# Two-layer network with mLSTM, windowed attention, conditioned norms and gated convolutional FFN

A Trainium2 kernel in Tile, and a series of changes to it. Each change is traced through the code, then its result is given.

The kernel runs two layers over 768 tokens packed as two sequences: an mLSTM mixer, then windowed attention, each followed by a feed-forward block with a short convolution and a gate. Most weight products split both fp32 operands into high and low float32r parts and sum three matmuls in PSUM. Scalar and vector engines evacuate PSUM and split tiles, the pool engine multiplies by the feed-forward gate, while the modulation vectors are computed by generators that `self.step` advances between other work. On-chip tiles come from tagged pools such as `slab` (six slots), `raw` (five), `nt` (eight) and `pa` (four). Data dependences order the engines, and a tile takes its slot at its first write, in written order within a tag.

## The inputs

The reference program's inputs, by name, type and shape:

~~~text
x_prompt: float32 [1, 256, 1024]
x_sample: float32 [1, 512, 1024]
c_prompt: float32 [1, 1024]
c_sample: float32 [1, 1024]
adaln_w: float32 [2, 1024, 6144]
adaln_b: float32 [2, 6144]
norm_g: float32 [2, 2, 1024]
mlstm_w_in: float32 [1, 1024, 4112]
mlstm_b_gate: float32 [1, 16]
mlstm_head_g: float32 [1, 4, 256]
mlstm_w_out: float32 [1, 1024, 1024]
attn_w_in: float32 [1, 1024, 1536]
attn_sink: float32 [1, 16]
attn_w_out: float32 [1, 1024, 1024]
rel_bias: float32 [32, 16]
ffn_w_up: float32 [2, 1024, 5632]
ffn_conv_w: float32 [2, 3, 5632]
ffn_conv_b: float32 [2, 5632]
ffn_w_down: float32 [2, 2816, 1024]
final_g: float32 [1024]
~~~

## The kernel

This version passes the check below. Parts that the changes do not touch are left out, as marked.

~~~python
from contextlib import ExitStack, contextmanager
import numpy as np
import concourse.bacc as bacc
import concourse.bass as bass
import concourse.tile as tile
from concourse import mybir
from concourse.bass_utils import run_bass_kernel_spmd
F32 = mybir.dt.float32
R = mybir.dt.float32r
AF = mybir.ActivationFunctionType
ALU = mybir.AluOpType
P = 128
D = 1024
KC = D // P
T = 768
SEQS = ((256, 768), (0, 256))
SAMPLE, PROMPT = (256, 768, 0), (0, 256, 1)
RANGES = ((256, 512, 0), (512, 768, 0), PROMPT)
H = T // 2
HALVES = ((0, H, None), (H, T, None))
GAP = 4
TG = T + GAP
DEPTH = 2
FF = 2816
FC = FF // P
NPART = FC // 2
EPS = 1e-6
LAG = 3
GROUP = 3
AHEAD = 6
HELD = float("inf")
BIG = 1.0e30
WINDOW = 128
NG = 0
AB = NG + 32
CW = AB + 96
CB = CW + 264
HG = CB + 88
FG = HG + 8
SK = FG + 8
BG = SK + 16
CT = BG + 2
NCST = CT + 16
ID = 0
MF = ID + P
MB = MF + P
OH = MB + P
NKC = OH + 512
U_MIN = 0
U_MOUT = 16
U_AIN = 20
U_AOUT = 26
U_FFN = 30
N_UNITS = U_FFN + DEPTH * NPART * 3
PAIRED = (0, 4, 1, 5, 2, 6, 3, 7)
def col(t):
    return t + (GAP if t >= 256 else 0)
def pieces(c0, c1):
    return [(max(c0, s0), min(c1, s1), q) for q, (s0, s1) in enumerate(SEQS) if max(c0, s0) < min(c1, s1)]
class Norm:
    def __init__(self, net, xt, rng, apply, on_pe=2, last=False, adds=None):
        self.net, self.xt, self.rng, self.apply = net, xt, rng, apply
        self.adds = adds or net.nc.gpsimd
        self.n = rng[1] - rng[0]
        self.sums = []
        self.on_pe = on_pe
        self.last = last
    def x(self, c):
        return self.xt[c // 4][:, c % 4, self.rng[0] : self.rng[1]]
# ... lines 70 to 79 left out
    def stages(self):
# ... lines 81 to 87 left out
        r = net.nt.tile([P, nb], F32, tag="nr", name=net.nm("nr"), bufs=3)
# ... lines 89 to 99 left out
    def run(self):
        for c in range(KC):
            self.square(c)
        for _ in self.stages():
            pass
class Net:
    def __init__(self, tc, ctx, io):
        self.tc, self.nc, self.io = tc, tc.nc, io
        pool = lambda n, **k: ctx.enter_context(tc.tile_pool(name=n, bufs=1, **k))
        self.cp = pool("consts")
        self.hp = pool("acts")
        self.stg = pool("stage")
        self.big = pool("big")
        self.nt = pool("normtmp")
        self.psp = pool("psum", space=bass.MemoryType.PSUM)
        self.dp = pool("scratch", space=bass.MemoryType.DRAM)
        self.turn = 0
        self.n = 0
        self.fill = iter(())
        self.pend = []
    def start(self, rng, gen):
        self.pend.append([next(gen), rng, gen])
    def tick(self, us):
        for p in list(self.pend):
            if p[0] is not HELD:
                p[0] -= us
            if p[0] <= 0:
                p[0] = next(p[2], None)
                if p[0] is None:
                    self.pend.remove(p)
    def advance(self, rng, until=None):
        for p in list(self.pend):
            while p[1] == rng and p[0] != until:
                p[0] = next(p[2], None)
                if p[0] is None:
                    self.pend.remove(p)
                if until is None:
                    break
    def take(self, rng):
        (p,) = [p for p in self.pend if p[1] == rng]
        self.pend.remove(p)
        return p[2]
    def ready(self, rng):
        for p in list(self.pend):
            if p[1][0] < rng[1] and rng[0] < p[1][1]:
                for _ in p[2]:
                    pass
                self.pend.remove(p)
    def nm(self, s):
        self.n += 1
        return f"{s}_{self.n}"
    @contextmanager
    def banks(self, fixed):
        with self.tc.tile_pool(name="ps", bufs=1, space=bass.MemoryType.PSUM) as self.pb:
            self.bank = [self.pb.tile([P, 512], F32, name=self.nm("ps")) for _ in range(4)] if fixed else None
            yield
    def ps(self):
        if self.bank is None:
            return self.pb.tile([P, 512], F32, tag="ps", name=self.nm("ps"), bufs=4)
        self.turn += 1
        return self.bank[self.turn % 4]
    def pa(self):
        return self.psp.tile([P, 512], F32, tag="pa", name=self.nm("pa"), bufs=4)
    def slab(self, shape, dt=F32):
        return self.big.tile(shape, dt, tag="slab", name=self.nm("slab"), bufs=6)
    def tmp(self, shape, dt=F32):
        return self.nt.tile(shape, dt, tag="nt", name=self.nm("nt"), bufs=8)
    def cst(self, col, n=1):
        return self.cstt[:, col : col + n]
    def mm(self, out, lhsT, rhs, start, stop):
        self.nc.tensor.matmul(out, lhsT, rhs, start=start, stop=stop)
    def fp_copy_split(self, hi, lo, src, scale=None):
        nc = self.nc
        if scale is None:
            nc.scalar.copy(hi, src)
            return nc.vector.tensor_tensor(lo, src, hi.bitcast(F32), ALU.subtract)
        else:
            nc.scalar.activation(hi, src, AF.Copy, scale=scale)
            return nc.vector.scalar_tensor_tensor(lo, src, scale, hi.bitcast(F32), ALU.mult, ALU.subtract)
    def raw(self, src):
        t = self.stg.tile([P, 1024], F32, tag="raw", name=self.nm("raw"), bufs=5)
        self.nc.sync.dma_start(t, src)
        return t
    def load(self, u, h):
        return self.raw(self.io["w"][u, :, h * 1024 : (h + 1) * 1024])
    def split(self, src):
        hi = self.stg.tile([P, 1024], R, tag="whi", name=self.nm("whi"), bufs=3)
        lo = self.stg.tile([P, 1024], R, tag="wlo", name=self.nm("wlo"), bufs=3)
        self.fp_copy_split(hi, lo, src)
        return hi, lo
    def halves(self, u):
        for h in range(2):
            yield h, self.split(self.load(u, h))
    def step(self, gen, n=1):
        for _ in range(n):
            next(gen, None)
    def gemmT(self, w, q, act=None):
        for o in self.gemmT_steps(w, q, act):
            pass
        self.tick((5.2, 2.6)[q])
        return o
    def gemmT_steps(self, w, q, act=None):
        s0, s1 = SEQS[q]
        wh, wl = (t.rearrange("p (k m) -> p k m", k=KC) for t in w)
        ps = self.ps()
        o = ps[:, : s1 - s0]
        for k in range(KC):
            if act is None:
                ah, al = self.hh[:, k, s0:s1], self.hl[:, k, s0:s1]
            else:
                ah, al = act(k, s0, s1)
            self.mm(o, wh[:, k], ah, k == 0, False)
            self.mm(o, wh[:, k], al, False, False)
            self.mm(o, wl[:, k], ah, False, k == KC - 1)
            yield o
    def window(self, items):
        bank = {}
        for rng in RANGES:
# ... lines 218 to 220 left out
            for i, (w, consume) in enumerate(items):
# ... lines 222 to 231 left out
                if c1 == s1:
                    consume(q, bank[i, q][:, : s1 - s0])
    def gemmN(self, u, evac):
        ws = []
        for _, (hi, lo) in self.halves(u):
            ws.append((hi.rearrange("p (k m) -> p k m", k=4), lo.rearrange("p (k m) -> p k m", k=4)))
        for t in range(T // P):
            ps = self.ps()
            o = ps[:, :256]
            for k in range(KC):
                wh, wl = ws[k // 4]
                ah, al = self.hh[:, k, t * P : (t + 1) * P], self.hl[:, k, t * P : (t + 1) * P]
                self.mm(o, ah, wh[:, k % 4], k == 0, False)
                self.mm(o, al, wh[:, k % 4], False, False)
                self.mm(o, ah, wl[:, k % 4], False, k == KC - 1)
            evac(t, o)
    def setup(self):
        nc, io, cp = self.nc, self.io, self.cp
        self.cstt = cp.tile([P, NCST], F32, name="cstt")
        nc.sync.dma_start(self.cstt, io["cst"])
        self.kct = cp.tile([P, 3 * P], F32, name="kct")
        nc.sync.dma_start(self.kct[:, :P], io["kc"][:, :P])
        self.ident = self.kct[:, ID : ID + P]
        self.ones = cp.tile([P, P], F32, name="ones")
        nc.vector.memset(self.ones, 1.0)
        self.inv = cp.tile([P, 2], F32, name="inv")
        nc.vector.memset(self.inv, 1.0 / D)
        self.mhalf = cp.tile([P, 8], F32, name="mhalf")
        nc.vector.memset(self.mhalf, -0.5)
        self.silc = cp.tile([P, KC, 32], F32, name="silc")
# ... lines 262 to 265 left out
        self.mod = [cp.tile([P, 48, 2], F32, name=f"mod{l}") for l in range(DEPTH)]
        self.gain = [[cp.tile([P, KC, 2], F32, name=f"gain{l}{i}") for i in range(2)] for l in range(DEPTH)]
        self.zh = self.hp.tile([P, 4, 4, H], R, name="zh")
        self.zl = self.hp.tile([P, 4, 4, H], R, name="zl")
        flat = lambda z: z.rearrange("p a b c -> p (a b c)").rearrange("p (k t) -> p k t", k=KC)
        self.hh, self.hl = flat(self.zh), flat(self.zl)
    def load_x(self, src, ranges=RANGES, xt=None):
        xt = xt or [self.slab([P, 4, T]) for _ in range(2)]
        for c0, c1, _ in ranges:
            for i in range(2):
                self.nc.sync.dma_start(xt[i][:, :, c0:c1], src[:, 4 * i : 4 * i + 4, c0:c1])
        return xt
    def save_x(self, xt, dst, rng):
        c0, c1, _ = rng
        for i in range(2):
            self.nc.sync.dma_start(dst[:, 4 * i : 4 * i + 4, c0:c1], xt[i][:, :, c0:c1])
    def adaln(self, l, th):
        nc = self.nc
        hold = None
        def fetch(i):
            nonlocal hold
            k, h = divmod(i, 2)
            c0 = th * 2048 + h * 1024
            src = self.io["adaln_w"][l, k * P : (k + 1) * P, c0 : c0 + 1024]
            if k < 2:
                return self.raw(src)
            z = (i - 4) % 3
            if z == 0:
                hold = self.slab([P, 3, 1024])
            nc.sync.dma_start(hold[:, z], src)
            return hold[:, z]
# ... lines 297 to 307 left out
        sb = self.stg.tile([P, 2, 256], F32, tag="raw", name=self.nm("sb"), bufs=5)
# ... lines 309 to 321 left out
        if th == 0:
            for s in range(2):
                nc.vector.scalar_tensor_tensor(
# ... lines 325 to 328 left out
                    ALU.add,
                    ALU.mult,
                )
        yield
    def adaln_g(self, l, grp):
        nc = self.nc
        fetch = lambda k: self.raw(
            self.io["adaln_w"][l, k * P : (k + 1) * P, grp * 1024 : (grp + 1) * 1024]
        )
        part = fetch(0)
        yield
        ps = self.ps()
        for k in range(KC):
            cur = part
            if k < KC - 1:
                part = fetch(k + 1)
            for g in range(4):
                r0 = 32 * g
                self.mm(
                    ps[r0 : r0 + 32, :256], self.silc[:, k, :], cur[:, g * 256 : (g + 1) * 256], k == 0, k == KC - 1
                )
            if k < KC - 1:
                yield
        sb = self.stg.tile([P, 2, P], F32, tag="raw", name=self.nm("sb"), bufs=5)
        nc.vector.tensor_copy(sb[:, 0], ps[:, :P])
        nc.scalar.copy(sb[:, 1], ps[:, P : 2 * P])
        pt = self.ps()[:, : 2 * P]
        for b in range(2):
            nc.tensor.transpose(pt[:, b * P : (b + 1) * P], sb[:, b], self.ident)
        src = pt.rearrange("p (b g s) -> p g b s", b=2, g=4)
        dst = self.mod[l][:, grp * 8 : (grp + 1) * 8, :].rearrange("p (g b) s -> p g b s", g=4)
# ... lines 360 to 362 left out
        i = {1: 0, 4: 1}.get(grp)
        if i is not None:
            for s in range(2):
                nc.vector.scalar_tensor_tensor(
                    self.gain[l][i][:, :, s], self.mod[l][:, grp * 8 : (grp + 1) * 8, s], 1.0,
                    self.cst(NG + (2 * l + i) * 8, 8), ALU.add, ALU.mult,
                )
        yield
    def adaln_v(self, l, pool):
# ... lines 372 to 376 left out
        )
        raw = fetch(*rows[0])
        yield
        for grp, k in rows:
            if k == 0:
                acc = pool.tile([P, 2, 1024], F32, tag="ada", name=self.nm("ada"), bufs=1)
            row = raw
            if (grp, k) != rows[-1]:
                raw = fetch(*rows[grp * KC + k + 1])
            for s in range(2):
                w = self.silc[:, k, s : s + 1]
                if k == 0:
                    nc.vector.tensor_scalar(acc[:, s], row, w, None, ALU.mult)
                else:
                    stt(acc[:, s], row, w, acc[:, s], ALU.mult, ALU.add)
            if k < KC - 1:
                yield
                continue
            ps = self.ps()
            for s in range(2):
                for b in range(2):
                    r0 = 32 * (2 * s + b)
                    self.mm(ps[r0 : r0 + 32, :], self.ones[:, :32], acc[:, s, b * 512 : (b + 1) * 512], True, True)
            sb = self.stg.tile([P, 2, 256], F32, tag="raw", name=self.nm("sb"), bufs=5)
            sb = [sb[:, z] for z in range(2)]
            nc.vector.tensor_copy(sb[0], ps[:, :256])
            nc.scalar.copy(sb[1], ps[:, 256:])
            pt = self.ps()
            for t in range(4):
                nc.tensor.transpose(
                    pt[:, t * P : (t + 1) * P], sb[t // 2][:, (t % 2) * P : (t % 2 + 1) * P], self.ident
                )
            src = pt.rearrange("p (t g s) -> p g t s", t=4, g=4)[:, :, :, 0]
# ... lines 410 to 413 left out
            i = {1: 0, 4: 1}.get(grp)
            if i is not None:
                for s in range(2):
                    stt(
# ... lines 418 to 434 left out
    def scaled(self, x, pr, rng):
        for c in range(KC):
            self.nc.vector.tensor_tensor(x(c), x(c), pr, ALU.mult)
        return ()
    def modulate(self, xt, rng, l, i):
        c0, c1, q = rng
        for c in range(KC):
            x = xt[c // 4][:, c % 4, c0:c1]
            self.nc.vector.tensor_scalar(
                x, x, self.gain[l][i][:, c, q : q + 1], self.mod[l][:, 24 * i + c, q : q + 1], ALU.mult, ALU.add
            )
            self.fp_copy_split(self.hh[:, c, c0:c1], self.hl[:, c, c0:c1], x)
# ... lines 447 to 459 left out
    def resid(self, xt, o, l, gc, c, rng):
        c0, c1, q = rng
        x = xt[c // 4][:, c % 4, c0:c1]
        self.nc.vector.scalar_tensor_tensor(x, o, self.mod[l][:, gc + c, q : q + 1], x, ALU.mult, ALU.add)
    def out_proj(self, u0, act, xt, l, apply):
        def tiles():
            kept = []
# ... lines 467 to 478 left out
        for i, (z, c, w) in enumerate(tiles()):
# ... lines 480 to 488 left out
            if i % KC == KC - 1:
                self.start(HALVES[z], norms[z].stages())
    def product(self, o, w, act, c0, c1):
        wh, wl = (t.rearrange("p (k m) -> p k m", k=KC) for t in w)
        for k in range(KC):
            if act is None:
                ah, al = self.hh[:, k, c0:c1], self.hl[:, k, c0:c1]
            else:
                ah, al = act(k, c0, c1)
            self.mm(o, wh[:, k], ah, k == 0, False)
            self.mm(o, wh[:, k], al, False, False)
            self.mm(o, wl[:, k], ah, False, k == KC - 1)
    def mlstm(self, pool, gw, xt):
        nc, io = self.nc, self.io
        T6 = T // P
        G = 36
        A = self.slab([P, 4, T])
        B = self.slab([P, 4, T])
# ... lines 507 to 509 left out
        def gates(q, o):
            s0, s1 = SEQS[q]
            nc.scalar.activation(gi[:, s0:s1], o[0:G], AF.Identity, bias=self.cstt[0:G, BG : BG + 1])
            nc.scalar.activation(gf[:, s0:s1], o[64 : 64 + G], AF.Identity, bias=self.cstt[0:G, BG + 1 : BG + 2])
        def keep(t, i, c):
            def evac(q, o):
                s0, s1 = SEQS[q]
                self.fp_copy_split(t[:, 0, c, s0:s1], t[:, 1, c, s0:s1], o, (1.0 / 16.0, None)[i])
            return evac
# ... lines 519 to 543 left out
        md = self.dp.tile([G, T], F32, name="mrows")
        nc.sync.dma_start(md, M)
        aT = pool.tile([P, T6, G], F32, name="aT")
        eT = pool.tile([P, T6, G], F32, name="eT")
        def columns(src, dst):
            pt = self.pa()[:, : T6 * G]
            for t in range(T6):
                nc.tensor.transpose(pt[:, t * G : (t + 1) * G], src[:, t * P : (t + 1) * P], self.ident[0:G, 0:G])
            nc.vector.tensor_copy(dst, pt.rearrange("p (t g) -> p t g", g=G))
        hsT = [self.slab([P, 4, T]) for _ in range(2)]
        for h in range(4):
# ... lines 555 to 579 left out
            qt, kt = qk
            def values():
                v = self.slab([P, 2, T6, 258], R)
                nc.vector.memset(v[:, 0, :, 256:258].bitcast(F32), 1.0)
                nc.vector.memset(v[:, 1, :, 256:258].bitcast(F32), 0.0)
                def evac(t, o):
                    self.fp_copy_split(v[:, 0, t, :256], v[:, 1, t, :256], o)
                    if t % 2 == 0:
                        self.step(self.fill)
                    elif h:
                        self.step(self.fillp)
                self.gemmN(U_MIN + 3 * h + 2, evac)
                return v
# ... lines 593 to 596 left out
            for q, (s0, s1) in enumerate(SEQS):
                n = (s1 - s0) // P
                for j in range(n):
                    kj = s0 // P + j
                    ks = slice(kj * P, (kj + 1) * P)
                    S = self.pa()[:, : s1 - s0]
# ... lines 603 to 608 left out
                    E = pool.tile([P, 640], F32, tag="E", name=self.nm("E"), bufs=2)
# ... lines 610 to 618 left out
                    nc.vector.tensor_tensor(E[:, :nb], S[:, :nb], E[:, :nb], ALU.mult)
                    nc.vector.tensor_tensor(E[:, nb:w], S[:, j * P :], E[:, nb:w], ALU.mult)
                    if q == 0:
                        t = [pool.tile([P, 640], R, tag="PT", name=self.nm("PT"), bufs=8) for _ in range(2)]
                        self.fp_copy_split(t[0][:, :w], t[1][:, :w], E[:, :w])
                        pts[q, j, 0] = [x[:, nb:w] for x in t]
                        pts[q, j, 1] = [x[:, :nb] for x in t]
                    else:
                        for d, cols in ((0, slice(nb, w)), (1, slice(0, nb))):
                            m = cols.stop - cols.start
                            pts[q, j, d] = [self.tmp([P, m], R) for _ in range(2)]
                            self.fp_copy_split(*pts[q, j, d], E[:, cols])
            if h:
                v = values()
            if h == 0:
                nc.vector.tensor_tensor(F, F, M, ALU.add)
                nc.scalar.activation(F, F, AF.Exp, scale=-1.0)
                columns(F, eT)
            ss = pool.tile([P, T6], F32, tag="ss", name=self.nm("ss"), bufs=2)
            for q, (s0, s1) in enumerate(SEQS):
                n = (s1 - s0) // P
                self.step(self.fillp, 2)
                hq = []
                for i in range(n):
                    ti = s0 // P + i
                    hs = pool.tile([P, 256], F32, tag="hs", name=self.nm("hs"), bufs=4)
                    hq.append(hs)
                    dn = pool.tile([P, 2], F32, tag="dn", name=self.nm("dn"), bufs=4)
                    out = []
                    for d in range(2):
                        o = self.pa()[:, :258]
                        js = range(0, i + 1) if d == 0 else range(i, n)
                        for j in js:
                            ph, pl = pts[q, j, d]
                            c0 = (i - j) * P if d == 0 else i * P
                            tj = s0 // P + j
                            self.mm(o, ph[:, c0 : c0 + P], v[:, 0, tj], j == js[0], False)
# ... lines 656 to 664 left out
                    sq = pool.tile([P, 256], F32, tag="sq", name=self.nm("sq"), bufs=1)
# ... lines 666 to 683 left out
        for u in range(4):
            for c, w in self.halves(U_MIN + 12 + u):
                ch = 2 * u + c
                for q, (s0, s1) in enumerate(SEQS):
                    o = self.gemmT(w, q)
                    self.step(self.fill)
                    sg = pool.tile([P, s1 - s0], F32, tag="E", name=self.nm("sg"), bufs=2)
# ... lines 691 to 694 left out
    def swa(self, pool):
        nc, io = self.nc, self.io
        oh = pool.tile([33, 512], F32, tag="t", name="oh", bufs=4)
        nc.sync.dma_start(oh, io["kc"][0:33, OH : OH + 512])
        rb = pool.tile([33, 16], F32, name="rb")
        nc.vector.memset(rb[32:33], 1.0)
        nc.sync.dma_start(rb[0:32], io["rel_bias"])
        def halves2(o, hh, ll, p0):
            src = o[p0 : p0 + 64]
            for b in (p0, 64 - p0):
                nc.scalar.copy(hh[b : b + 64], src)
            for b in (p0, 64 - p0):
                nc.vector.tensor_tensor(ll[b : b + 64], src, hh[p0 : p0 + 64].bitcast(F32), ALU.subtract)
        kk = [self.slab([P, 2, 2, T], R) for _ in range(2)]
        def keys(c):
            def evac(q, o):
                s0, s1 = SEQS[q]
                for e in range(2):
                    halves2(o, kk[c][:, e, 0, s0:s1], kk[c][:, e, 1, s0:s1], 64 * e)
            return evac
        qts = [None] * 4
        def queries(u, c):
            if c == 0:
                qts[u] = self.slab([P, 4, T], R)
            qt = qts[u]
            def evac(q, o):
                s0, s1 = SEQS[q]
                for e in range(2):
                    src = o[64 * e : 64 * e + 64]
                    hi = qt[64 * e : 64 * e + 64, 2 * c + e, s0:s1]
                    lo = qt[64 - 64 * e : 128 - 64 * e, 2 * c + e, s0:s1]
                    nc.scalar.activation(hi, src, AF.Copy, scale=0.125)
                    nc.vector.scalar_tensor_tensor(lo, src, 0.125, hi.bitcast(F32), ALU.mult, ALU.subtract)
            return evac
        items = [(w, keys(c)) for c, w in self.halves(U_AIN)]
        rest = self.halves(U_AIN + 2)
        items.append((next(rest)[1], queries(0, 0)))
        self.window(items)
        pb = self.pa()[0:16]
        self.mm(pb, rb, oh, True, True)
        bs = pool.tile([16, 512], F32, tag="t", name="bs", bufs=4)
        nc.scalar.copy(bs, pb)
        bd = self.dp.tile([16, 512], F32, name="brow")
        nc.sync.dma_start(bd, bs)
        v = pool.tile([P, T // P, 256], F32, name="vn")
        self.gemmN(U_AIN + 1, lambda t, o: nc.scalar.copy(v[:, t], o))
        att = [self.slab([P, 4, T]) for _ in range(2)]
        def weights():
            yield next(rest)[1]
            for u in range(1, 4):
                for _, w in self.halves(U_AIN + 2 + u):
                    yield w
        def project():
            ws = weights()
            nxt = next(ws)
            for j in range(1, 8):
                w, nxt = nxt, next(ws, None)
                evac = queries(j // 2, j % 2)
                for q in range(2):
                    for o in self.gemmT_steps(w, q):
                        yield
                    evac(q, o)
        def pack(c):
            for s0, s1 in SEQS:
                self.fp_copy_split(self.hh[:, c, s0:s1], self.hl[:, c, s0:s1], att[c // 4][:, c % 4, s0:s1])
        class Block:
            pass
        blocks = []
        for j in range(8):
            for q, (s0, s1) in enumerate(SEQS):
# ... lines 765 to 774 left out
        def scores(b):
            j, kv = b.j, b.j // 2
            if j not in bias:
                bias[j] = []
                for e in range(2):
                    bt = pool.tile([P, 384], F32, tag="bt", name=self.nm("bt"), bufs=3)
                    row = bd[2 * j + e : 2 * j + e + 1]
                    nc.sync.dma_start(
                        bt, bass.AP(tensor=row.tensor, offset=row.offset, ap=[[1, P], [1, 384]])
                    )
                    bias[j].append(bt)
            co = (b.lo - b.i + 1) * P
            k0 = b.s0 + b.lo * P
            q0 = b.s0 + b.i * P
            K = b.K
            b.t = t = pool.tile([P, 2, 384], F32, tag="t", name=self.nm("t"), bufs=4)
            st = pool.tile([P, 8], F32, tag="st", name=self.nm("st"), bufs=6)
            rm, mx, sm, rd = (st[:, 2 * z : 2 * z + 2] for z in range(4))
            for e in range(2):
                S = self.pa()[:, :K]
                qb = qts[j // 2][:, 2 * (j % 2) + e, q0 : q0 + P]
                for z in range(2):
                    self.mm(S, qb, kk[kv // 2][:, kv % 2, z, k0 : k0 + K], z == 0, z == 1)
                nc.vector.tensor_tensor_reduce(
                    out=t[:, e, :K], in0=S, in1=bias[j][e][:, 384 - co - K : 384 - co][:, ::-1], op0=ALU.add, op1=ALU.max,
                    scale=1.0, scalar=-BIG, accum_out=rm[:, e : e + 1],
                )
            sk = self.cst(SK + 2 * j, 2)
            nc.vector.tensor_tensor(mx, rm, sk, ALU.max)
            nc.vector.tensor_tensor(rd, sk, mx, ALU.subtract)
            nc.vector.tensor_scalar(mx, mx, -1.0, None, ALU.mult)
            for e in range(2):
                nc.scalar.activation(
                    t[:, e, :K], t[:, e, :K], AF.Exp, bias=mx[:, e : e + 1], accum_out=sm[:, e : e + 1]
                )
            nc.scalar.activation(rd, rd, AF.Exp)
            nc.vector.tensor_tensor(rd, rd, sm, ALU.add)
            nc.vector.reciprocal(rd, rd)
            for e in range(2):
                nc.gpsimd.tensor_scalar(t[:, e, :K], t[:, e, :K], rd[:, e : e + 1], 1.0, ALU.mult, ALU.mult)
        def flip(b):
            b.pt = pool.tile([P, 2, 384], F32, tag="pt", name=self.nm("pt"), bufs=5)
            for e in range(2):
                pp = self.pa()[:, : b.K]
                for kb in range(b.nk):
                    ks = slice(kb * P, (kb + 1) * P)
                    nc.tensor.transpose(pp[:, ks], b.t[:, e, ks], self.ident)
                if e:
                    nc.vector.tensor_copy(b.pt[:, e, : b.K], pp)
                else:
                    nc.scalar.copy(b.pt[:, e, : b.K], pp)
        def values(b):
            j, kv = b.j, b.j // 2
            if b.i == 0:
                po[j, b.q] = self.ps()
            o = po[j, b.q]
            for kb in range(b.nk):
                for e in range(2):
                    self.mm(
                        o[64 * e : 64 * e + 64, b.i * P : (b.i + 1) * P],
                        v[:, b.s0 // P + b.lo + kb, kv * 64 : (kv + 1) * 64],
                        b.pt[:, e, kb * P : (kb + 1) * P],
                        kb == 0,
                        kb == b.nk - 1,
                    )
            if b.i == b.n - 1:
                nc.scalar.copy(att[j // 4][:, j % 4, b.s0 : b.s1], o[:, : b.s1 - b.s0])
        fill = project()
        nb = len(blocks)
        packed = done = 0
        with self.tc.manual_schedule(engines={mybir.EngineType.PE}):
            for x in range(nb + LAG + 1):
                while done < min(113, AHEAD + (x + 1) * (113 - AHEAD) // 40):
                    next(fill, None)
                    done += 1
                if x < nb:
                    scores(blocks[x])
                if LAG <= x < nb + LAG:
                    flip(blocks[x - LAG])
                if x > LAG and (x - LAG) % GROUP == 0:
                    for b in blocks[x - LAG - GROUP : x - LAG]:
                        values(b)
                    if x >= 36 and b.i == b.n - 1 and b.q == 1:
                        while packed <= b.j:
                            pack(packed)
                            packed += 1
        return None
    B11, B21, T2, T3, T1, T4, B22 = range(7)
    def quarter(self, i):
        y = lambda z: z.rearrange("p j k t -> p (j k) t")
        if i < 2:
            return [[y(z)[:, 4 * i + k] for k in range(4)] for z in (self.yh, self.yl)]
        if i < 6:
            return [[y(z)[:, 4 * i - 8 + k] for k in range(4)] for z in (self.zh, self.zl)]
        return self.b22
    def combined(self, l, i, pool):
        nc = self.nc
        one = lambda dt: pool.tile([P, H], dt, tag="bq", name=self.nm("bq"), bufs=8)
        full = {}
        def put(j, k, src):
            hi, lo = self.quarter(j)
            return self.fp_copy_split(hi[k], lo[k], src)
        def modulate(b, c, x, pr, rng):
            c0, c1, _ = rng
# ... lines 879 to 885 left out
        def apply(x, pr, rng):
# ... lines 887 to 896 left out
            dsh = pool.tile([P, 4], F32, name="dsh")
# ... lines 898 to 900 left out
            def scale(c):
                stt(held[:, c], x(c), self.gain[l][i][:, c, q : q + 1], pr, ALU.mult, ALU.mult)
            late = []
            def put_late(j, k, src):
                hi, lo = self.quarter(j)
                nc.scalar.copy(hi[k], src)
                flush()
                late.append((lo[k], src, hi[k].bitcast(F32)))
            def flush():
                while late:
                    nc.vector.tensor_tensor(*late.pop(), ALU.subtract)
# ... lines 912 to 930 left out
            for k in range(4):
                hi, lo = self.b22[0][k], self.b22[1][k]
                nc.scalar.activation(hi, held[:, 4 + k], AF.Identity, bias=sh(4 + k))
                flush()
                stt(lo, held[:, 4 + k], sh(4 + k), hi.bitcast(F32), ALU.add, ALU.subtract)
            yield HELD
            for k in range(4):
                stt(held[:, k], held[:, 4 + k], dsh[:, k : k + 1], held[:, k], ALU.add, ALU.subtract)
                put_late(self.T3, k, held[:, k])
                yield HELD
            flush()
            yield HELD
        return apply
    def quarters(self, o, w, j, start):
        hi, lo = self.quarter(j)
        wh, wl = (t.rearrange("p (k m) -> p k m", k=4) for t in w)
        mm = self.nc.tensor.matmul
        for k in range(4):
            mm(o, wh[:, k], hi[k], start=start and k == 0, stop=False, skip_group_check=True)
            mm(o, wh[:, k], lo[k], start=False, stop=False, skip_group_check=True)
            mm(o, wl[:, k], hi[k], start=False, stop=k == 3, skip_group_check=True)
        self.tick(2.1)
    def evict(self, r, o):
        for p0, p1, _ in pieces(0, H):
            self.nc.scalar.copy(r[:, col(p0) : col(p0) + p1 - p0], o[:, p0:p1])
    def outset(self, o, w, r1):
        part = lambda i: [t[:, 512 * i : 512 * (i + 1)] for t in w]
        self.quarters(o, part(0), self.B11, True)
        self.nc.scalar.copy(r1[:, col(H) :], o)
        yield
        self.quarters(o, part(1), self.B21, False)
        self.evict(r1, o)
    def pair(self, pool, u, bank, rows, rest=False):
        nc = self.nc
        r1, r2 = rows
        rb, ra = (self.load(u, h) for h in (1, 0))
        q = [t[:, 512 * i : 512 * (i + 1)] for t in (ra, rb) for i in range(2)]
        tt = nc.gpsimd.tensor_tensor
        tt(q[2], q[2], q[3], ALU.add)
        if not rest:
            wa = self.split(ra)
        tt(q[0], q[2], q[0], ALU.subtract)
        tt(q[1], q[1], q[0], ALU.subtract)
        s1h, s1l = (pool.tile([P, 512], R, tag=t, name=self.nm(t), bufs=1) for t in ("s1h", "s1l"))
        part = lambda w, i: [t[:, 512 * i : 512 * (i + 1)] for t in w]
        fork = r1[:, col(H) :]
        if not rest:
            fork = a = bank(0)
            self.quarters(a, part(wa, 0), self.B11, True)
        self.fp_copy_split(s1h, s1l, q[2])
        tt(q[2], q[3], q[0], ALU.subtract)
        wc = self.split(ra)
        wb = self.split(rb)
        e, b = bank(1), bank(2)
        nc.scalar.copy(b, fork)
        p5 = self.tmp([P, H])
        def fifth():
            self.quarters(e, (s1h, s1l), self.T1, True)
            nc.scalar.copy(p5, e)
        if not rest:
            fifth()
        self.quarters(b, part(wc, 0), self.T2, False)
        d = bank(3)
        nc.scalar.copy(d, b)
        if rest:
            fifth()
        else:
            self.quarters(a, part(wa, 1), self.B21, False)
            self.evict(r1, a)
        self.quarters(d, part(wb, 0), self.T3, False)
        u3 = self.tmp([P, H])
        nc.scalar.copy(u3, d)
        self.quarters(b, part(wc, 1), self.B22, False)
        nc.vector.tensor_tensor(r1[:, col(H) :], b, p5, ALU.add)
        nc.vector.tensor_tensor(r2[:, col(H) :], e, u3, ALU.add)
        self.quarters(d, part(wb, 1), self.T4, False)
        self.evict(r2, d)
    def prepare(self, u0, l):
        flat = [z.rearrange("p j k t -> p (j k t)") for z in (self.zh, self.zl)]
        place = lambda j: [z[:, j : j + 1024] for z in flat]
        ahead = [place(12 * H), place(4 * H)]
        wa = place(0)
# ... lines 1013 to 1020 left out
    def head(self, u0, last_tile, pool, urows, mark, early):
# ... lines 1022 to 1026 left out
        s1 = [
            [pool.tile([P, 512], R, tag=t, name=self.nm(t), bufs=1) for t in ("s1h", "s1l")],
# ... lines 1029 to 1050 left out
        def split(src, to=None):
            hi, lo = to or (self.stg.tile([P, 1024], R, tag=t, name=self.nm(t), bufs=3) for t in ("whi", "wlo"))
            nc.scalar.copy(hi, src)
            return (hi, lo), lambda: nc.vector.tensor_tensor(lo, src, hi.bitcast(F32), ALU.subtract)
# ... lines 1055 to 1103 left out
        (e, b, d), (e2, b2, d2) = banks
        (r1, r2), (r3, r4) = rows
        second_half = lambda r: r[:, col(H) :]
        self.quarters(b, part(wc[0], 0), self.T2, False)
        step(2)
        nc.scalar.copy(d, b)
        step()
        self.quarters(b2, part(wc[1], 0), self.T2, False)
        step()
        nc.scalar.copy(d2, b2)
        low()
        self.quarters(b, part(wc[0], 1), self.B22, False)
        step(2)
        wb[1], low = split(rb[1])
        step(3)
        self.quarters(b2, part(wc[1], 1), self.B22, False)
        self.quarters(d, part(wb[0], 0), self.T3, False)
        act = nc.scalar.copy(u3[0], d)
        low()
        dve = tt(second_half(r1), b, p5[0], ALU.add)
        self.quarters(d2, part(wb[1], 0), self.T3, False)
        nc.scalar.copy(u3[1], d2)
        tt(second_half(r2), e, u3[0], ALU.add)
        tt(second_half(r3), b2, p5[1], ALU.add)
        self.quarters(d, part(wb[0], 1), self.T4, False)
        self.evict(r2, d)
        tt(second_half(r4), e2, u3[1], ALU.add)
        self.quarters(d2, part(wb[1], 1), self.T4, False)
        self.evict(r4, d2)
        return act.ins, dve.ins
    def ffn(self, l, xt, pool, last_tile, apply, keep=None):
        nc = self.nc
        u0 = U_FFN + l * NPART * 3
        early = self.prepare(u0, l)
        next(last_tile)
        urows = [self.slab([P, 4, TG]) for _ in range(2)]
        for urow in urows:
            nc.gpsimd.memset(urow[:, :, 256 : 256 + GAP], 0.0)
        behind = []
        def conv(u, y, ch):
            cb = self.cst(CB + l * 44 + ch)
            w = lambda tap: self.cst(CW + (l * 44 + ch) * 3 + tap)
            nc.scalar.activation(y, u, AF.Identity, bias=cb, scale=w(1))
            stt = nc.vector.scalar_tensor_tensor
            stt(y[:, 1:], u[:, :-1], w(0), y[:, 1:], ALU.mult, ALU.add)
            stt(y[:, :-1], u[:, 1:], w(2), y[:, :-1], ALU.mult, ALU.add)
        def up(p):
            urow = urows[0] if p == 0 else urows[1]
            fixed = lambda i: self.bank[i][:, :H]
            if p == 0:
                eng = mybir.EngineType
                self.ready(HALVES[0])
                with self.tc.manual_schedule(engines={eng.PE, eng.Activation, eng.DVE}):
                    behind[:] = self.head(u0, last_tile, pool, urows, mark, early)
            for i in range(2):
                if p:
                    rows = [urow[:, 2 * i + j] for j in range(2)]
                    with ExitStack() as order:
                        for ins in behind[2 * i :] if p == 1 else ():
                            order.enter_context(self.tc.issue_after(ins))
                        self.pair(pool, u0 + 3 * p + i, fixed, rows, rest=p == 1)
                if i == 0:
                    yrow = self.slab([P, 4, TG])
                    g = self.slab([P, 2, 2, TG], R)
                for j in range(2):
                    y = yrow[:, 2 * i + j]
                    conv(urow[:, 2 * i + j], y, i * FC + 2 * p + j)
                    if i == 0:
                        nc.scalar.activation(y, y, AF.Silu)
                    else:
                        nc.gpsimd.tensor_tensor(y, y, yrow[:, j], ALU.mult)
                        self.fp_copy_split(g[:, 0, j], g[:, 1, j], y)
            return g
        def mark(t):
            hi, _ = self.quarter(self.B11)
            self.mm(t, hi[0][:, :P], hi[0], True, True)
        def down(p, g):
            ws = (w for _, w in self.halves(u0 + 3 * p + 2))
            chunk = lambda w, i: [t[:, 512 * i : 512 * (i + 1)] for t in w]
            def tile(w, c, rng):
                s0, s1, _ = rng
                o = self.pa()[:, : s1 - s0]
                cs = slice(c % 4 * P, (c % 4 + 1) * P)
                for i in range(2):
                    wh, wl = chunk(w, i)
                    gh, gl = (g[:, z, i, col(s0) : col(s0) + s1 - s0] for z in range(2))
                    self.mm(o, wh[:, cs], gh, i == 0, False)
                    self.mm(o, wh[:, cs], gl, False, False)
                    self.mm(o, wl[:, cs], gh, False, i == 1)
                self.resid(xt, o, l, 40, c, rng)
            if p < NPART - 1:
# ... lines 1195 to 1217 left out
    def run(self):
        tc = self.tc
        self.setup()
        with self.banks(False), tc.tile_pool(name="mlstm", bufs=1) as pool:
            act = self.first(pool)
        xs = self.dp.tile([P, KC, T], F32, name="xs")
        for l in range(DEPTH):
            if l == 1:
                with self.banks(False), tc.tile_pool(name="swa", bufs=1) as pool:
                    act = self.swa(pool)
            with self.banks(True), tc.tile_pool(name="ffn", bufs=1) as pool:
                self.yh = pool.tile([P, 2, 4, H], R, name="yh")
                self.yl = pool.tile([P, 2, 4, H], R, name="yl")
# ... lines 1231 to 1252 left out
        def chain(*gens):
            for g in gens:
                yield from g
# ... lines 1256 to 1261 left out
def _colpack(a):
    a = a.reshape(a.shape[:-1] + (-1, P))
    return np.moveaxis(a, -1, 0).reshape(P, -1)
def _unit_T(w):
    return w.reshape(KC, P, 2, P).transpose(1, 2, 0, 3).reshape(P, 2048)
def _unit_N(w):
    return w.reshape(KC, P, 256).transpose(1, 0, 2).reshape(P, 2048)
def _unit_D(w):
    return w.reshape(2, P, 2, 512).transpose(1, 2, 0, 3).reshape(P, 2048)
def _buckets():
    out = np.zeros(511, np.int64)
    edges = [8, 12, 16, 23, 32, 46, 64, 91]
    for i in range(511):
        rel = i - 255
        n = abs(rel)
        b = n if n < 8 else 7 + sum(n >= e for e in edges)
        out[i] = b + (16 if rel > 0 else 0)
    return out
# ... lines 1280 to 1343 left out
def build(arr):
    from contextlib import ExitStack
    nc = bacc.Bacc("TRN2", target_bir_lowering=False, num_devices=1, dynamic_dma_scratch_size=1024)
    io = {
        n: nc.dram_tensor(f"in_{n}_dram", a.shape, mybir.dt.from_np(a.dtype), kind="ExternalInput").ap()
        for n, a in arr.items()
    }
    io["y"] = nc.dram_tensor("out_0_dram", (P, KC, T), F32, kind="ExternalOutput").ap()
# ... lines 1352 to 1354 left out
def kernel(**inputs):
    arr = _pack({n: np.asarray(a) for n, a in inputs.items()})
    nc = build(arr)
    r = run_bass_kernel_spmd(nc, [{f"in_{n}_dram": a for n, a in arr.items()}], core_ids=[0])
    y = r.results[0]["out_0_dram"].transpose(1, 0, 2).reshape(D, T).T
    return (
        np.ascontiguousarray(y[0:256]).reshape(1, 256, D),
        np.ascontiguousarray(y[256:768]).reshape(1, 512, D),
    )
~~~

## The check

Each version is built for the chip and then run in the instruction-level simulator with its race detector on. The run must end, and the outputs must be finite and agree with the reference within bounds. A version can fail by a data race (a PSUM bank conflict among them), a semaphore race, a deadlock, NaN or inf, wrong values, a read of memory that it has not written, or a refusal by the build. The simulator fills memory that was never written with NaN and refuses most reads of bytes that still belong to an earlier tile. Tile gives a tile its slot at its first write; tiles of one tag take their slots in the order in which the code first writes them, while other ready work may be reordered; a deadlock over slots is found when the kernel is built.

## Change 1, to the kernel above

This one passes the check and is taken as given; some later changes start from it.

~~~diff
--- before.py
+++ after.py
@@ -117,6 +117,7 @@
         self.n = 0
         self.fill = iter(())
         self.pend = []
+        self.early = {}
     def start(self, rng, gen):
         self.pend.append([next(gen), rng, gen])
     def tick(self, us):
@@ -189,7 +190,10 @@
         return hi, lo
     def halves(self, u):
         for h in range(2):
-            yield h, self.split(self.load(u, h))
+            yield h, self.early.pop((u, h), None) or self.split(self.load(u, h))
+    def prefetch(self, u):
+        for h in range(2):
+            self.early[u, h] = self.split(self.load(u, h))
     def step(self, gen, n=1):
         for _ in range(n):
             next(gen, None)
@@ -634,6 +638,7 @@
                 nc.vector.tensor_tensor(F, F, M, ALU.add)
                 nc.scalar.activation(F, F, AF.Exp, scale=-1.0)
                 columns(F, eT)
+            self.prefetch(U_MIN + (3 * h + 3, 12)[h == 3])
             ss = pool.tile([P, T6], F32, tag="ss", name=self.nm("ss"), bufs=2)
             for q, (s0, s1) in enumerate(SEQS):
                 n = (s1 - s0) // P
@@ -941,14 +946,19 @@
             flush()
             yield HELD
         return apply
-    def quarters(self, o, w, j, start):
+    def quarters(self, o, w, j, start, low=None):
         hi, lo = self.quarter(j)
         wh, wl = (t.rearrange("p (k m) -> p k m", k=4) for t in w)
         mm = self.nc.tensor.matmul
         for k in range(4):
             mm(o, wh[:, k], hi[k], start=start and k == 0, stop=False, skip_group_check=True)
             mm(o, wh[:, k], lo[k], start=False, stop=False, skip_group_check=True)
-            mm(o, wl[:, k], hi[k], start=False, stop=k == 3, skip_group_check=True)
+            if not low:
+                mm(o, wl[:, k], hi[k], start=False, stop=k == 3, skip_group_check=True)
+        if low:
+            low()
+            for k in range(4):
+                mm(o, wl[:, k], hi[k], start=False, stop=k == 3, skip_group_check=True)
         self.tick(2.1)
     def evict(self, r, o):
         for p0, p1, _ in pieces(0, H):
@@ -960,7 +970,7 @@
         yield
         self.quarters(o, part(1), self.B21, False)
         self.evict(r1, o)
-    def pair(self, pool, u, bank, rows, rest=False):
+    def pair(self, pool, u, bank, rows, rest=False, behind=None):
         nc = self.nc
         r1, r2 = rows
         rb, ra = (self.load(u, h) for h in (1, 0))
@@ -991,7 +1001,10 @@
             fifth()
         self.quarters(b, part(wc, 0), self.T2, False)
         d = bank(3)
-        nc.scalar.copy(d, b)
+        fork = nc.scalar.copy(d, b)
+        if behind:
+            with self.tc.issue_after(fork.ins):
+                behind()
         if rest:
             fifth()
         else:
@@ -1119,9 +1132,8 @@
         self.quarters(b2, part(wc[1], 1), self.B22, False)
         self.quarters(d, part(wb[0], 0), self.T3, False)
         act = nc.scalar.copy(u3[0], d)
-        low()
+        self.quarters(d2, part(wb[1], 0), self.T3, False, low)
         dve = tt(second_half(r1), b, p5[0], ALU.add)
-        self.quarters(d2, part(wb[1], 0), self.T3, False)
         nc.scalar.copy(u3[1], d2)
         tt(second_half(r2), e, u3[0], ALU.add)
         tt(second_half(r3), b2, p5[1], ALU.add)
@@ -1147,6 +1159,15 @@
             stt = nc.vector.scalar_tensor_tensor
             stt(y[:, 1:], u[:, :-1], w(0), y[:, 1:], ALU.mult, ALU.add)
             stt(y[:, :-1], u[:, 1:], w(2), y[:, :-1], ALU.mult, ALU.add)
+        held = []
+        def silu(yrow):
+            for j in range(2):
+                nc.scalar.activation(yrow[:, j], yrow[:, j], AF.Silu)
+        def product(yrow, g):
+            for j in range(2):
+                y = yrow[:, 2 + j]
+                nc.gpsimd.tensor_tensor(y, y, yrow[:, j], ALU.mult)
+                self.fp_copy_split(g[:, 0, j], g[:, 1, j], y)
         def up(p):
             urow = urows[0] if p == 0 else urows[1]
             fixed = lambda i: self.bank[i][:, :H]
@@ -1155,24 +1176,26 @@
                 self.ready(HALVES[0])
                 with self.tc.manual_schedule(engines={eng.PE, eng.Activation, eng.DVE}):
                     behind[:] = self.head(u0, last_tile, pool, urows, mark, early)
+            yrow = self.slab([P, 4, TG])
+            g = self.slab([P, 2, 2, TG], R)
             for i in range(2):
                 if p:
                     rows = [urow[:, 2 * i + j] for j in range(2)]
                     with ExitStack() as order:
                         for ins in behind[2 * i :] if p == 1 else ():
                             order.enter_context(self.tc.issue_after(ins))
-                        self.pair(pool, u0 + 3 * p + i, fixed, rows, rest=p == 1)
+                        other = p == i == 1
+                        bank = lambda j: self.pa()[:, :H] if j == 1 and other else fixed(j)
+                        self.pair(pool, u0 + 3 * p + i, bank, rows, p == 1, held.pop() if held else None)
+                for j in range(2):
+                    conv(urow[:, 2 * i + j], yrow[:, 2 * i + j], i * FC + 2 * p + j)
                 if i == 0:
-                    yrow = self.slab([P, 4, TG])
-                    g = self.slab([P, 2, 2, TG], R)
-                for j in range(2):
-                    y = yrow[:, 2 * i + j]
-                    conv(urow[:, 2 * i + j], y, i * FC + 2 * p + j)
-                    if i == 0:
-                        nc.scalar.activation(y, y, AF.Silu)
-                    else:
-                        nc.gpsimd.tensor_tensor(y, y, yrow[:, j], ALU.mult)
-                        self.fp_copy_split(g[:, 0, j], g[:, 1, j], y)
+                    held.append(lambda: silu(yrow))
+            if p:
+                product(yrow, g)
+            else:
+                gate = held.pop()
+                held.append(lambda: (gate(), product(yrow, g)))
             return g
         def mark(t):
             hi, _ = self.quarter(self.B11)
~~~

## Change 2, on top of change 1

~~~diff
--- before.py
+++ after.py
@@ -339,21 +339,22 @@
         fetch = lambda k: self.raw(
             self.io["adaln_w"][l, k * P : (k + 1) * P, grp * 1024 : (grp + 1) * 1024]
         )
-        part = fetch(0)
+        part = [fetch(0), fetch(1)]
         yield
         ps = self.ps()
-        for k in range(KC):
-            cur = part
-            if k < KC - 1:
-                part = fetch(k + 1)
-            for g in range(4):
-                r0 = 32 * g
-                self.mm(
-                    ps[r0 : r0 + 32, :256], self.silc[:, k, :], cur[:, g * 256 : (g + 1) * 256], k == 0, k == KC - 1
-                )
-            if k < KC - 1:
+        for k in range(0, KC, 2):
+            with self.tc.manual_schedule(engines={mybir.EngineType.PE}):
+                for z in (1, 0):
+                    for g in range(4):
+                        self.mm(
+                            ps[32 * g : 32 * g + 32, :256], self.silc[:, k + z, :],
+                            part[z][:, g * 256 : (g + 1) * 256], k + 1 - z == 0, k + 1 - z == KC - 1,
+                        )
+            if k < KC - 2:
+                part = [fetch(k + 2), fetch(k + 3)]
                 yield
-        sb = self.stg.tile([P, 2, P], F32, tag="raw", name=self.nm("sb"), bufs=5)
+                yield
+        sb = self.tmp([P, 2, P])
         nc.vector.tensor_copy(sb[:, 0], ps[:, :P])
         nc.scalar.copy(sb[:, 1], ps[:, P : 2 * P])
         pt = self.ps()[:, : 2 * P]
@@ -396,13 +397,13 @@
             if k < KC - 1:
                 yield
                 continue
-            ps = self.ps()
-            for s in range(2):
-                for b in range(2):
-                    r0 = 32 * (2 * s + b)
-                    self.mm(ps[r0 : r0 + 32, :], self.ones[:, :32], acc[:, s, b * 512 : (b + 1) * 512], True, True)
-            sb = self.stg.tile([P, 2, 256], F32, tag="raw", name=self.nm("sb"), bufs=5)
-            sb = [sb[:, z] for z in range(2)]
+            with self.tc.high_priority():
+                ps = self.ps()
+                for s in range(2):
+                    for b in range(2):
+                        r0 = 32 * (2 * s + b)
+                        self.mm(ps[r0 : r0 + 32, :], self.ones[:, :32], acc[:, s, b * 512 : (b + 1) * 512], True, True)
+            sb = [self.tmp([P, 256]) for _ in range(2)]
             nc.vector.tensor_copy(sb[0], ps[:, :256])
             nc.scalar.copy(sb[1], ps[:, 256:])
             pt = self.ps()
~~~

The change makes `adaln_g` fetch and multiply rows in pairs, second row first, moves its `sb` and `adaln_v`'s from `raw` to `tmp`, and raises the priority of `adaln_v`'s summing matmuls. Two things are to be checked: whether the eight `nt` slots can serve `sb` while `pts` tiles are live, and whether the start and stop flags fall on the first and last matmul of each group in `ps`.

Tag `nt` has eight slots. For `q == 1` the sequence is (0, 256), so `n` is 2, and `pts[q, j, d] = [self.tmp([P, m], R) for _ in range(2)]` writes 2 × 2 × 2 = 8 tiles, whose readers are the `q == 1` products. For `h` above 0, `values()` stands between, and its `evac` advances the row-by-row generators with `self.step`. The step of `adaln_v` there that ends a group writes `sb[0]`, a ninth `nt` tile; the `sb` of `adaln_g` queues behind it.

While `sb[0]` waits, the transposes cannot write `pt`, and `gemmN`'s remaining `ps` tiles stand behind `pt` in their tag, so `v` tile 5 stays unwritten. At `q == 0`, the `d == 1` sum of `i = 3` reads only tile 5 of `v`, so its `pa` tile cannot be first written. The `pa` tiles of the `q == 1` sums stand behind it in their tag, so no `pts` tile is released and the circle closes.

The flags are right: `k + 1 - z` is 0 at the first matmul of each quadrant and 7 at the last.

Verdict: it deadlocks.

Result: the version deadlocked.

~~~text
DeadlockException: Deadlock detected!
Tile nt_516_3611 (needed by I-3613, InstTensorCopy from kernel.py::407) is waiting for a slot of tag 'nt' of pool 'normtmp' (bufs=8); all of that tag's slots are held by nt_493_3473, nt_494_3474, nt_495_3477, nt_496_3478, nt_499_3494, nt_500_3495, nt_501_3498, nt_502_3499.
Tile whi_530_3735 (needed by I-3737, InstTensorCopy from kernel.py::175) is waiting for a slot of tag 'whi' of pool 'stage' (bufs=3); all of that tag's slots are held by whi_505_3507, whi_508_3513, whi_527_3729.
Tile raw_606_4227 (needed by I-4228, InstDMACopy from kernel.py::182) is waiting for a slot of tag 'raw' of pool 'stage' (bufs=5); all of that tag's slots are held by raw_529_3733, raw_583_4060, raw_592_4134, raw_596_4165, raw_604_4218.
[cut]
~~~

## Change 3, to the kernel above

~~~diff
--- before.py
+++ after.py
@@ -27,7 +27,6 @@
 EPS = 1e-6
 LAG = 3
 GROUP = 3
-AHEAD = 6
 HELD = float("inf")
 BIG = 1.0e30
 WINDOW = 128
@@ -738,18 +737,14 @@
         nc.sync.dma_start(bd, bs)
         v = pool.tile([P, T // P, 256], F32, name="vn")
         self.gemmN(U_AIN + 1, lambda t, o: nc.scalar.copy(v[:, t], o))
+        _, w = next(rest)
+        evac = queries(0, 1)
+        for q in range(2):
+            evac(q, self.gemmT(w, q))
         att = [self.slab([P, 4, T]) for _ in range(2)]
-        def weights():
-            yield next(rest)[1]
-            for u in range(1, 4):
-                for _, w in self.halves(U_AIN + 2 + u):
-                    yield w
-        def project():
-            ws = weights()
-            nxt = next(ws)
-            for j in range(1, 8):
-                w, nxt = nxt, next(ws, None)
-                evac = queries(j // 2, j % 2)
+        def project(u):
+            for c, w in self.halves(U_AIN + 2 + u):
+                evac = queries(u, c)
                 for q in range(2):
                     for o in self.gemmT_steps(w, q):
                         yield
@@ -839,25 +834,28 @@
                     )
             if b.i == b.n - 1:
                 nc.scalar.copy(att[j // 4][:, j % 4, b.s0 : b.s1], o[:, : b.s1 - b.s0])
-        fill = project()
+        fill = iter(())
         nb = len(blocks)
-        packed = done = 0
-        with self.tc.manual_schedule(engines={mybir.EngineType.PE}):
-            for x in range(nb + LAG + 1):
-                while done < min(113, AHEAD + (x + 1) * (113 - AHEAD) // 40):
-                    next(fill, None)
-                    done += 1
-                if x < nb:
-                    scores(blocks[x])
-                if LAG <= x < nb + LAG:
-                    flip(blocks[x - LAG])
-                if x > LAG and (x - LAG) % GROUP == 0:
-                    for b in blocks[x - LAG - GROUP : x - LAG]:
-                        values(b)
-                    if x >= 36 and b.i == b.n - 1 and b.q == 1:
-                        while packed <= b.j:
-                            pack(packed)
-                            packed += 1
+        packed = 0
+        for x in range(nb + LAG + 1):
+            if x < nb:
+                if x % 12 == 0:
+                    for _ in fill:
+                        pass
+                    u = x // 12 + 1
+                    fill = project(u) if u < 4 else iter(())
+                scores(blocks[x])
+            for _ in range(3):
+                next(fill, None)
+            if LAG <= x < nb + LAG:
+                flip(blocks[x - LAG])
+            if x > LAG and (x - LAG) % GROUP == 0:
+                for b in blocks[x - LAG - GROUP : x - LAG]:
+                    values(b)
+                if x >= 36 and b.i == b.n - 1 and b.q == 1:
+                    while packed <= b.j:
+                        pack(packed)
+                        packed += 1
         return None
     B11, B21, T2, T3, T1, T4, B22 = range(7)
     def quarter(self, i):
~~~

The change splits `project` into one generator per unit, computes `queries(0, 1)` before the block loop, and drops the manual PE schedule and `AHEAD` pacing. Two things are to be checked: whether every `qts` slice is written before `scores` reads it, and whether the six `slab` slots can serve `kk`, `qts` and `att` in their new first-write order without a circular wait.

`queries(0, 0)` is an item of `self.window(items)`, and `queries(0, 1)` now evacuates both `gemmT` results before the block loop, which completes `qts[0]`. Each `j` has 4 + 2 blocks, so unit `u` serves blocks 12u to 12u + 11. At `x % 12 == 0`, `for _ in fill` runs the old generator past its last `evac`, ahead of `scores(blocks[x])`. `project(1)`, `project(2)` and `project(3)` are thus exhausted by x = 12, 24 and 36, where `qts[1]`, `qts[2]` and `qts[3]` are first read. `pack` first overwrites `hh` at x = 39, behind the last product that reads it.

In tag `slab`, `kk[0]`, `kk[1]` and `qts[0]` come before the loop. A generator's first `evac` falls in its ninth call, so `qts[1]` is first written at x = 2, `qts[2]` at 14, `qts[3]` at 26; `att[0]` comes at 9 and `att[1]` at 33. `qts[0]` is last read at x = 11, `qts[1]` and `kk[0]` at 23. At most five of the eight are live at once, and the seventh and eighth wait only for readers written earlier, so no circle forms.

Verdict: it passes the check.

Result: the version passed the check.

## Change 4, on top of change 1

~~~diff
--- before.py
+++ after.py
@@ -339,19 +339,20 @@
         fetch = lambda k: self.raw(
             self.io["adaln_w"][l, k * P : (k + 1) * P, grp * 1024 : (grp + 1) * 1024]
         )
-        part = fetch(0)
+        part = [fetch(0), fetch(1)]
         yield
         ps = self.ps()
-        for k in range(KC):
-            cur = part
-            if k < KC - 1:
-                part = fetch(k + 1)
-            for g in range(4):
-                r0 = 32 * g
-                self.mm(
-                    ps[r0 : r0 + 32, :256], self.silc[:, k, :], cur[:, g * 256 : (g + 1) * 256], k == 0, k == KC - 1
-                )
-            if k < KC - 1:
+        for k in range(0, KC, 2):
+            with self.tc.manual_schedule(engines={mybir.EngineType.PE}):
+                for z in (1, 0):
+                    for g in range(4):
+                        self.mm(
+                            ps[32 * g : 32 * g + 32, :256], self.silc[:, k + z, :],
+                            part[z][:, g * 256 : (g + 1) * 256], k + 1 - z == 0, k + 1 - z == KC - 1,
+                        )
+            if k < KC - 2:
+                part = [fetch(k + 2), fetch(k + 3)]
+                yield
                 yield
         sb = self.stg.tile([P, 2, P], F32, tag="raw", name=self.nm("sb"), bufs=5)
         nc.vector.tensor_copy(sb[:, 0], ps[:, :P])
~~~

The change makes `adaln_g` fetch rows two at a time and multiply each pair second row first under a manual PE schedule. Two things are to be checked: whether the five `raw` slots suffice, in first-write order, for the row pairs, `sb` and the other `raw` tiles, and whether the start and stop flags fall on the first and last matmul issued into each quadrant of `ps`.

Tag `raw` has five slots. A suspended `adaln_g` holds one pair, and `part = [fetch(k + 2), fetch(k + 3)]` stands behind the eight matmuls that read the old pair, so it never holds more than two rows. `adaln_v` holds one row between steps, and within a step two rows, or one row and `sb`. In `halves` and `prefetch`, which serve `mlstm`, `load` hands its tile straight to `split`. In written order that makes 2 + 2 = 4 during a step of `adaln_v` and 2 + 1 + 1 = 4 at a weight load; `adaln_g` writes its own `sb` after its last pair is read. The earliest unissued instruction therefore always finds a `raw` slot.

`part[z]` is row `k + z` and meets `self.silc[:, k + z, :]`. Each quadrant receives rows 1, 0, 3, 2, 5, 4, 7, 6. `k + 1 - z` is 0 only for row 1 and `KC - 1` only for row 6, so start falls on the first matmul and stop on the last. By the Trainium skill's PSUM page a start clears written-bits only in the quadrants it writes, so the four values of `g` do not disturb each other.

Verdict: it passes the check.

Result: the version passed the check.

## Change 5, to the kernel above

~~~diff
--- before.py
+++ after.py
@@ -844,7 +844,7 @@
         packed = done = 0
         with self.tc.manual_schedule(engines={mybir.EngineType.PE}):
             for x in range(nb + LAG + 1):
-                while done < min(113, AHEAD + (x + 1) * (113 - AHEAD) // 40):
+                while done < min(112, AHEAD + (x + 1) * (112 - AHEAD) // 40):
                     next(fill, None)
                     done += 1
                 if x < nb:
~~~

The change lowers from 113 to 112 the cap on steps that the block loop in `swa` takes from `project`, in both the limit and the pacing formula. Two things are to be checked: whether the steps taken run every `evac` in `project`, so that all of `qts[3]` is written, and whether the new pacing finishes each earlier `qts` slice before `scores` reads it.

`project` runs `j` from 1 to 7, and for each of two sequences passes on the `KC` = 8 yields of `gemmT_steps`: 7 × 2 × 8 = 112 yields. `evac(q, o)` stands behind the eighth yield and runs only in the following call. For `j` = 7 and `q` = 1 that is call 113, and the loop stops at 112. `queries(3, 1)` never writes entries 2 and 3 of `qts[3]` for tokens 0 to 255.

For the pacing, slice (j, 0) needs call 16j − 7 by x = 6j, and slice (j, 1) needs call 16j + 1 by x = 6j + 4. At x = 6, `done` is 6 + 7 × 106 // 40 = 24 against 9; at x = 36 it is 104 against 89; at x = 40 it is 112 against 97. Every slice up to (7, 0) is in time.

At x = 46, `scores` reads `qts[3][:, 2 + e, 0:128]` as `qb`. `qts[3]` is the seventh of the `kk`, `qts` and `att` tiles to be first written into six `slab` slots, so those bytes still belong to an earlier tile and the matmul's read is refused. A chip would score with stale bytes.

Verdict: it reads memory that it has not written, or goes out of bounds.

Result: the version read memory that it had not written, or went out of bounds.

~~~text
RuntimeError: Attempt to read data for sbuf tensor slab_1590_11663 (id: 1085) accessed memory that's potentially conflicting with
  - slab_1319_9893 (line 164, 
~~~

## Change 6, to the kernel above

~~~diff
--- before.py
+++ after.py
@@ -335,21 +335,22 @@
         fetch = lambda k: self.raw(
             self.io["adaln_w"][l, k * P : (k + 1) * P, grp * 1024 : (grp + 1) * 1024]
         )
-        part = fetch(0)
+        part = [fetch(0), fetch(1)]
         yield
         ps = self.ps()
-        for k in range(KC):
-            cur = part
-            if k < KC - 1:
-                part = fetch(k + 1)
-            for g in range(4):
-                r0 = 32 * g
-                self.mm(
-                    ps[r0 : r0 + 32, :256], self.silc[:, k, :], cur[:, g * 256 : (g + 1) * 256], k == 0, k == KC - 1
-                )
-            if k < KC - 1:
+        for k in range(0, KC, 2):
+            with self.tc.manual_schedule(engines={mybir.EngineType.PE}):
+                for z in (1, 0):
+                    for g in range(4):
+                        self.mm(
+                            ps[32 * g : 32 * g + 32, :256], self.silc[:, k + z, :],
+                            part[z][:, g * 256 : (g + 1) * 256], k + 1 - z == 0, k + 1 - z == KC - 1,
+                        )
+            if k < KC - 2:
+                part = [fetch(k + 2), fetch(k + 3)]
                 yield
-        sb = self.stg.tile([P, 2, P], F32, tag="raw", name=self.nm("sb"), bufs=5)
+                yield
+        sb = self.tmp([P, 2, P])
         nc.vector.tensor_copy(sb[:, 0], ps[:, :P])
         nc.scalar.copy(sb[:, 1], ps[:, P : 2 * P])
         pt = self.ps()[:, : 2 * P]
@@ -392,13 +393,13 @@
             if k < KC - 1:
                 yield
                 continue
-            ps = self.ps()
-            for s in range(2):
-                for b in range(2):
-                    r0 = 32 * (2 * s + b)
-                    self.mm(ps[r0 : r0 + 32, :], self.ones[:, :32], acc[:, s, b * 512 : (b + 1) * 512], True, True)
-            sb = self.stg.tile([P, 2, 256], F32, tag="raw", name=self.nm("sb"), bufs=5)
-            sb = [sb[:, z] for z in range(2)]
+            with self.tc.high_priority():
+                ps = self.ps()
+                for s in range(2):
+                    for b in range(2):
+                        r0 = 32 * (2 * s + b)
+                        self.mm(ps[r0 : r0 + 32, :], self.ones[:, :32], acc[:, s, b * 512 : (b + 1) * 512], True, True)
+            sb = [self.tmp([P, 256]) for _ in range(2)]
             nc.vector.tensor_copy(sb[0], ps[:, :256])
             nc.scalar.copy(sb[1], ps[:, 256:])
             pt = self.ps()
~~~

The change pairs the row fetches and matmuls of `adaln_g`, takes `sb` in `adaln_g` and `adaln_v` from `tmp`, and wraps `adaln_v`'s `ones` matmuls in high priority. Two things are to be checked: whether the row pairs and other loads share five `raw` slots without a circular wait under the PE order, and whether `sb` can always obtain `nt` slots beside the `pts` tiles.

A suspended `adaln_g` holds two `raw` rows and fetches the next pair only behind the eight matmuls that read it. `adaln_v` holds one row, two during its step, and `load` in `halves` is followed at once by `split`. In written order that is at most four of five slots, so `raw` starts no circle.

Tag `nt` has eight slots. At `q == 1`, two values of `j`, two of `d` and two halves make eight `pts` tiles, read by the `q == 1` products. For `h` above 0, `values()` runs in between, and its `evac` steps the generators. The step of `adaln_v` that ends a group there needs a ninth tile for `sb[0]`; `adaln_g`'s `sb` stands behind it.

Until `sb[0]` is written, `pt` is not, and the `ps` tiles that `gemmN` still needs follow `pt` in their tag. `v` tile 5 stays missing. At `q == 0`, the `d == 1` sum of `i = 3` reads only that tile of `v`, so its `pa` tile cannot be first written, and the `pa` tiles of the `q == 1` sums stand behind it in their tag. The eight `pts` tiles are never released to `sb[0]`.

Verdict: it deadlocks.

Result: the version deadlocked.

~~~text
DeadlockException: Deadlock detected!
Tile nt_516_3611 (needed by I-3613, InstTensorCopy from kernel.py::403) is waiting for a slot of tag 'nt' of pool 'normtmp' (bufs=8); all of that tag's slots are held by nt_493_3473, nt_494_3474, nt_495_3477, nt_496_3478, nt_499_3494, nt_500_3495, nt_501_3498, nt_502_3499.
Tile whi_575_3988 (needed by I-3990, InstTensorCopy from kernel.py::174) is waiting for a slot of tag 'whi' of pool 'stage' (bufs=3); all of that tag's slots are held by whi_505_3507, whi_508_3513, whi_566_3914.
Tile raw_606_4227 (needed by I-4228, InstDMACopy from kernel.py::181) is waiting for a slot of tag 'raw' of pool 'stage' (bufs=5); all of that tag's slots are held by raw_574_3986, raw_583_4060, raw_592_4134, raw_596_4165, raw_604_4218.
[cut]
~~~
